# A change to a kernel

A Trainium2 kernel in raw Bass. Each change is traced through the code before it is run; then its result is given, and at the end why.

## The inputs

From the reference program:

~~~python
D_MODEL = 1024
BATCH = 1
SEQ = 256
DEPTH = 2
CHUNK = 64
N_MIXERS = 3
ROPE_THETA = 500000.0
EPS = 1e-6
NEG = -1e30
SWA_HEADS = 16
SWA_KV_HEADS = 2
SWA_HEAD_DIM = 64
SWA_WINDOW = 128
SWA_WINDOW_CHUNKS = SWA_WINDOW // CHUNK
SWA_ROT_DIM = SWA_HEAD_DIM // 4
SWA_QKV_DIM = (SWA_HEADS + 2 * SWA_KV_HEADS) * SWA_HEAD_DIM
SSM_D_INNER = 2 * D_MODEL
SSM_HEAD_DIM = 64
SSM_HEADS = SSM_D_INNER // SSM_HEAD_DIM
SSM_GROUPS = 8
SSM_STATE = 128
SSM_CONV = 4
SSM_BLOCK = CHUNK
SSM_CONV_DIM = SSM_D_INNER + 2 * SSM_GROUPS * SSM_STATE
SSM_IN_DIM = SSM_D_INNER + SSM_CONV_DIM + SSM_HEADS
MLA_HEADS = 16
MLA_Q_RANK = 768
MLA_KV_RANK = 256
MLA_NOPE_DIM = 64
MLA_ROPE_DIM = 32
MLA_V_DIM = 64
MLA_Q_BLOCK = 128
MLA_DOWN_DIM = MLA_Q_RANK + MLA_KV_RANK + MLA_ROPE_DIM
D_FF = 3584
N_EXPERTS = 8
TOP_K = 2
kernel_name = 'hybrid_swa_ssd_mla_moe_trunk'
~~~

The reference program's inputs, by name, type and shape:

~~~text
x: float32 [1, 256, 1024]
positions: int32 [1, 256]
ln_mix: float32 [2, 1024]
ln_ffn: float32 [2, 1024]
ln_final: float32 [1024]
swa_w_qkv: float32 [1, 1024, 1280]
swa_b_qkv: float32 [1, 1280]
swa_sinks: float32 [1, 16]
swa_w_o: float32 [1, 1024, 1024]
ssm_w_in: float32 [1, 1024, 6176]
ssm_conv_w: float32 [1, 4, 4096]
ssm_conv_b: float32 [1, 4096]
ssm_dt_bias: float32 [1, 32]
ssm_a_log: float32 [1, 32]
ssm_d: float32 [1, 32]
ssm_norm: float32 [1, 2048]
ssm_w_out: float32 [1, 2048, 1024]
mla_w_down: float32 [0, 1024, 1056]
mla_q_norm: float32 [0, 768]
mla_kv_norm: float32 [0, 256]
mla_w_uq: float32 [0, 768, 1536]
mla_w_ukv: float32 [0, 256, 2048]
mla_w_o: float32 [0, 1024, 1024]
ffn_w_gu: float32 [1, 1024, 7168]
ffn_w_down: float32 [1, 3584, 1024]
moe_w_router: float32 [1, 1024, 8]
moe_w_gu: float32 [1, 8, 1024, 7168]
moe_w_down: float32 [1, 8, 3584, 1024]
~~~

## The kernel

This version passes the check below. Parts that the changes do not touch are left out, as marked.

~~~python
import math
from contextlib import ExitStack
import numpy as np
import concourse.bass as bass
from concourse import mybir
ALU = mybir.AluOpType
ACT = mybir.ActivationFunctionType
F32 = mybir.dt.float32
F32R = mybir.dt.float32r
I32 = mybir.dt.int32
AXX = mybir.AxisListType.X
AXXY = mybir.AxisListType.XY
P = 128
T = 256
TT = T // P
D = 1024
KD = D // P
EPS = 1e-6
CH = 64
HEADS, KV, HD = 16, 2, 64
PAIRS = HEADS // 2
QKV = (HEADS + 2 * KV) * HD
ROT = HD // 4
NF = ROT // 2
THETA = 500000.0
FF = 3584
KF = FF // P
NJ = FF // 512
WIDE = [2] * (NJ // 2) + [NJ % 2]
FIRST = [8 * j for j in range(len(WIDE))]
ALIGN = 512
DI = 2 * D
KI = DI // P
G, REP, N = 8, 4, 128
SH = G * REP
CONV = 4
CT = (DI + 2 * G * N) // P
E = 8
RING = 6
SPLIT = 3
AHEAD = 3
HI = 6
LEAD = 4
FAR = 4096.0
SLOT = 2048
LAYER_CHUNKS = 6 * NJ
def build(nc, x, positions, ln_mix, ln_ffn, ln_final, swa_w_qkv, swa_b_qkv, swa_sinks, swa_w_o,
          ssm_w_in, ssm_conv_w, ssm_conv_b, ssm_dt_bias, ssm_a_log, ssm_d, ssm_norm, ssm_w_out,
          ffn_w_gu, ffn_w_down, moe_w_router, moe_w_gu, moe_w_down, out):
    ctx = ExitStack()
    def sb(name, shape, dt=F32):
        align = ALIGN if math.prod(shape[1:]) >= ALIGN // 4 else 32
        return ctx.enter_context(nc.sbuf_tensor(name, shape, dt, align_bytes=align))
    def sem(name):
        return ctx.enter_context(nc.semaphore(name))
    with ctx:
        def block_of(w, k0, k, a, n):
            return w.rearrange("(k p) n -> p k n", p=P)[:, k0:k0 + k, a:a + n]
        def halves(w, a, n):
            return [[(block_of(w, k0, 4, a, n), 4, 0, n)] for k0 in (0, 4)]
        B0, C0 = DI + DI, DI + DI + G * N
        stream = []
        for a, n in ((1024, 256), (0, 512), (512, 512)):
            stream += halves(swa_w_qkv[0], a, n)
        for half in range(2):
            for a in (0, 512):
                stream.append(halves(swa_w_o[0], a, 512)[half])
        for j in range(NJ):
            stream += halves(ffn_w_gu[0], j * 512, 512) + halves(ffn_w_gu[0], FF + j * 512, 512)
        for c in range(KF // 2):
            stream.append([(block_of(ffn_w_down[0], 2 * c, 2, 0, D), 2, 0, D)])
        for a in range(0, DI, 512):
            stream += halves(ssm_w_in[0], a, 512)
        for g in range(G):
            for k0 in (0, 4):
                stream.append([(block_of(ssm_w_in[0], k0, 4, DI + 256 * g, 256), 4, 0, 256),
                               (block_of(ssm_w_in[0], k0, 4, B0 + 128 * g, 128), 4, 256, 128),
                               (block_of(ssm_w_in[0], k0, 4, C0 + 128 * g, 128), 4, 384, 128)])
        for c in range(KI // 2):
            stream.append([(block_of(ssm_w_out[0], 2 * c, 2, 0, D), 2, 0, D)])
        QKV0, WO0, FGU0 = 0, 6, 10
        FDN0 = FGU0 + 4 * NJ
        Z0 = FDN0 + KF // 2
        GR0, SO0, MOE0 = Z0 + 8, Z0 + 8 + 2 * G, Z0 + 8 + 2 * G + KI // 2
        assert len(stream) == MOE0 and MOE0 % RING == 0 and LAYER_CHUNKS % RING == 0
        def phase(**shapes):
            with ExitStack() as held:
                return [held.enter_context(nc.sbuf_tensor(name, [P, *s[0]], s[1], align_bytes=ALIGN))[:]
                        for name, s in shapes.items()]
        ring = sb("ring", [P, RING, SLOT])
        w_lo = sb("w_lo", [P, SPLIT, SLOT], F32R)
        _, hT, hT_hi, hT_lo = phase(w_hi_dense=((SPLIT, SLOT), F32R), hT=((KD, T), F32), hT_hi=((KD, T), F32R),
                                    hT_lo=((KD, T), F32R))
        _, decay_mov, decay_stat, after, ident_r = phase(
            w_hi_again=((SPLIT, SLOT), F32R), decay_mov=((TT, REP, P), F32R), decay_stat=((2, 3, P), F32R),
            after=((P,), F32R), ident_r=((P,), F32R))
        w_hi = sb("w_hi", [P, HI, SLOT], F32R)
        slot_loaded = [sem(f"slot_loaded{r}") for r in range(RING)]
        hi_ready = sem("hi_ready")
        lo_ready = sem("lo_ready")
        chunk_used = sem("chunk_used")
        def loads_until(n):
            return sum(16 * len(stream[m]) for m in range(n % RING, n + 1, RING))
        slot_base = [loads_until(MOE0 - RING + r) for r in range(RING)]
        def chunk(n, w, depth=SPLIT):
            return tuple(v[:, n % d, 0:SLOT // w * w].rearrange("p (k n) -> p k n", n=w)
                         for v, d in ((w_hi, depth), (w_lo, SPLIT)))
        h = sb("h", [P, TT, D])
        xs = sb("xs", [P, TT, D])
# ... lines 110 to 142 left out
        xg_rows = nc.dram_tensor("xg_rows", (2 * E + 2, P, D), F32).ap()
        y_rows = nc.dram_tensor("y_rows", (2 * E, P, D), F32).ap()
# ... lines 145 to 155 left out
        S_BANKS = {(0, 0): (1, 2), (0, 1): (3, 0), (1, 0): (4, 5), (1, 1): (6, 7)}
        O_BANK = {(0, 0): 1, (0, 1): 3, (1, 0): 4, (1, 1): 6}
# ... lines 158 to 163 left out
        XC = xs[:].rearrange("p t (a b) -> p (t a b)", b=T).rearrange("p (s a b) -> p s a b", s=2, b=T)
# ... lines 165 to 174 left out
        bank = [ctx.enter_context(nc.psum_tensor(f"bank{i}", [P, 512], F32)) for i in range(8)]
        FIRST_AT = [(2, 0), (2, 1), (3, 0), (3, 1), (4, 0), (4, 1), (5, 0), (6, 0)]
# ... lines 177 to 180 left out
        def of_part(t, q, part):
            return sm[:, t, q].rearrange("p (a x i) -> p x a i", a=2, x=2)[:, part]
        def inv_of(q):
            return st[:, q, 6:8]
        def gu_chunk(c):
            k, n = (2, 1024) if c < 24 else (4, 512)
            gu, q = (c // 4 % 2, c % 4) if c < 24 else (c // 2 % 2, c % 2)
            return k * q, k, gu * FF + c // 8 * 1024, n
        def place_of(head):
            return (head % 2) * PAIRS + head // 2
        x0_loaded, x1_loaded, ident_ready, gains0_loaded, gains0_T = map(
            sem, ("x0_loaded", "x1_loaded", "ident_ready", "gains0_loaded", "gains0_T"))
        gains0_sb, inv_ready = sem("gains0_sb"), sem("inv_ready")
        pos_loaded, vec_loaded, bc_loaded, bias_loaded, dtw_loaded = map(
            sem, ("pos_loaded", "vec_loaded", "bc_loaded", "bias_loaded", "dtw_loaded"))
        const_ready, vec_T, vec_sb = map(sem, ("const_ready", "vec_T", "vec_sb"))
        sq_done, var_done, sqrt_done, xs_done, xT_mm, hT_done, h_done = map(
            sem, ("sq_done", "var_done", "sqrt_done", "xs_done", "xT_mm", "hT_done", "h_done"))
        angle_done, trig_done, qkv_mm, qkv_sb, rope_done, qkT_mm, qkT_sb, s_mm, sm_sub, sm_exp = map(
            sem, ("angle_done", "trig_done", "qkv_mm", "qkv_sb", "rope_done", "qkT_mm", "qkT_sb", "s_mm",
                  "sm_sub", "sm_exp"))
        p_ready, pT_mm, pT_sb, o_mm, o_sb, wo_mm = map(
            sem, ("p_ready", "pT_mm", "pT_sb", "o_mm", "o_sb", "wo_mm"))
        fd_first, hn_done, hn_hi, hn_lo, inv_mm = map(sem, ("fd_first", "hn_done", "hn_hi", "hn_lo", "inv_mm"))
        f_gate, f_up, f_silu, f_h, f_T, f_Tsb = map(
            sem, ("f_gate", "f_up", "f_silu", "f_h", "f_T", "f_Tsb"))
        c_dt, c_nabs, c_e, c_u1, c_ln, c_ea, c_dtA, c_acol, c_z, c_zs = map(
            sem, ("c_dt", "c_nabs", "c_e", "c_u1", "c_ln", "c_ea", "c_dtA", "c_acol", "c_z", "c_zs"))
        c_sums, c_sumsT, c_parts, c_stat, c_abx, c_exp0 = map(
            sem, ("c_sums", "c_sumsT", "c_parts", "c_stat", "c_abx", "c_exp0"))
        c_proj, c_u, c_pad, c_conv, c_xc, c_xT, c_cb, c_abc, c_xd, c_exp, c_m, c_y, c_yadd = map(
            sem, ("c_proj", "c_u", "c_pad", "c_conv", "c_xc", "c_xT", "c_cb", "c_abc", "c_xd",
                  "c_exp", "c_m", "c_y", "c_yadd"))
        c_gated, c_sq, c_var, c_sqrt, c_yT, c_yTsb = map(
            sem, ("c_gated", "c_sq", "c_var", "c_sqrt", "c_yT", "c_yTsb"))
        r_logit, r_max, r_exp, r_sel, r_cnt, r_passes, r_slots = map(
            sem, ("r_logit", "r_max", "r_exp", "r_sel", "r_cnt", "r_passes", "r_slots"))
        rwg_ready, column_ready, so_first, raw_T, r_mm, r_sb, sel_ready, first_mm, first_hi = map(
            sem, ("rwg_ready", "column_ready", "so_first", "raw_T", "r_mm", "r_sb", "sel_ready", "first_mm", "first_hi"))
        last_ready, last_T, last_sb, y_left, y_right, back_mm, h_final, sq_final, y_added = map(
            sem, ("last_ready", "last_T", "last_sb", "y_left", "y_right", "back_mm", "h_final", "sq_final",
                  "y_added"))
        rows_ready, rows_sent, xg_loaded, xg_T, xg_hi, xg_lo = map(
            sem, ("rows_ready", "rows_sent", "xg_loaded", "xg_T", "xg_hi", "xg_lo"))
        m_silu, m_h, m_T, m_This, m_Tsb, m_y, m_ysb, y_stored, y_got_in = map(
            sem, ("m_silu", "m_h", "m_T", "m_This", "m_Tsb", "m_y", "m_ysb", "y_stored", "y_got_in"))
        y_free, zeros_ready, rows_cleared = map(sem, ("y_free", "zeros_ready", "rows_cleared"))
        out_ready, out_stored = map(sem, ("out_ready", "out_stored"))
        ffn_gain_loaded, gain_loaded = map(sem, ("ffn_gain_loaded", "gain_loaded"))
        hT_his, hT_los, o_los, f_This, c_yThi = map(sem, ("hT_his", "hT_los", "o_los", "f_This", "c_yThi"))
        block = ctx.enter_context(nc.Block())
        @block.sync
        def _(sp):
            sp.dma_start(gains0[0:16, :], ln_mix.rearrange("l (k p) -> (l k) p", p=P)).then_inc(gains0_loaded, 16)
            for n, pieces in enumerate(stream):
                if n >= RING:
                    sp.wait_ge(lo_ready, n - RING + 1)
                for src, k, a, w in pieces:
                    width = sum(p[3] for p in pieces)
                    dst = ring[:, n % RING, 0:k * width].rearrange("p (k n) -> p k n", n=width)
                    sp.dma_start(dst[:, :, a:a + w], src).then_inc(slot_loaded[n % RING], 16)
            def experts_chunks(at, e, a, b):
                for c in range(a, b):
                    sp.wait_ge(lo_ready, at * LAYER_CHUNKS + (MOE0 + c - RING + 1))
                    if c < 4 * NJ:
                        k0, k, a, n = gu_chunk(c)
                        src = block_of(moe_w_gu[0, e], k0, k, a, n)
                    else:
                        n = D
                        src = block_of(moe_w_down[0, e], 2 * (c - 4 * NJ), 2, 0, D)
                    dst = ring[:, c % RING, :].rearrange("p (k n) -> p k n", n=n)
                    sp.dma_start(dst, src).then_inc(slot_loaded[c % RING], 16)
            experts_chunks(0, 0, 0, RING)
            sp.wait_ge(r_passes, 1)
            last = sp.value_load(last_i[0:1, 0:1], min_val=E - 1, max_val=2 * E - 1)
            with sp.Fori(0, last, E) as first:
                with sp.Fori(0, E - 1) as e:
                    experts_chunks(first + e, e, RING, LAYER_CHUNKS)
                    experts_chunks(first + e + 1, e + 1, 0, RING)
                experts_chunks(first + (E - 1), E - 1, RING, LAYER_CHUNKS)
                experts_chunks(first + E, 0, 0, RING)
            for t in range(TT):
                sp.wait_ge(out_ready, t + 1)
                sp.dma_start(out[0, t * P:(t + 1) * P], xs[:, t]).then_inc(out_stored, 16)
            sp.wait_ge(out_stored, 16 * TT)
        @block.gpsimd
        def _(pool_e):
            pool_e.memset(ident[:], 0.0)
            pool_e.drain()
            pool_e.affine_select(out=ident[:], in_=ident[:], compare_op=ALU.not_equal, fill=1.0, base=0,
                                 pattern=[[-1, P]], channel_multiplier=1).then_inc(ident_ready, 1)
            pool_e.memset(zeros[:], 0.0).then_inc(zeros_ready, 1)
            pool_e.memset(masked[:], -1e30)
            pool_e.memset(tri[:], 1.0)
            pool_e.memset(tri_lt[:], 1.0)
            pool_e.memset(ones[:], 1.0)
            pool_e.memset(jlt[:], 1.0)
            for i in range(NF):
                pool_e.memset(invf[:, i:i + 1], float(np.float32(THETA ** (-2.0 * i / ROT))))
            pool_e.iota(first_slot[:], [[0, TT], [P, E]], base=0, channel_multiplier=0,
                        allow_small_or_imprecise_dtypes=True)
            pool_e.drain()
            pool_e.affine_select(out=tri[:], in_=tri[:], compare_op=ALU.is_ge, fill=0.0, base=0,
                                 pattern=[[1, P]], channel_multiplier=-1)
            pool_e.affine_select(out=tri_lt[:], in_=tri_lt[:], compare_op=ALU.is_ge, fill=0.0, base=-1,
                                 pattern=[[1, P]], channel_multiplier=-1)
            pool_e.affine_select(out=jlt[:], in_=jlt[:], compare_op=ALU.is_ge, fill=0.0, base=-1,
                                 pattern=[[1, E], [-1, E]], channel_multiplier=0)
            pool_e.drain()
            pool_e.memset(root_table[:], 0.0).then_inc(const_ready, 1)
            pool_e.wait_ge(slot_loaded[1], 16)
            for dst, a in ((bias_kv, 1024), (bias_q0, 0), (bias_q1, 512)):
                pool_e.dma_start(dst, swa_b_qkv[0, a:a + dst.shape[-1]].partition_broadcast(P)).then_inc(bias_loaded, 16)
            for dst, src in ((sinks_in, swa_sinks), (dtb, ssm_dt_bias), (alog, ssm_a_log), (dsk, ssm_d)):
                pool_e.dma_start(dst[:], src[0].partition_broadcast(P)).then_inc(bc_loaded, 16)
            pool_e.dma_start(rw[:], moe_w_router[0].rearrange("(k p) e -> p k e", p=P)).then_inc(bc_loaded, 16)
            pool_e.dma_start(dtw[:], block_of(ssm_w_in[0], 0, KD, C0 + G * N, SH)).then_inc(dtw_loaded, 16)
            pool_e.wait_ge(zeros_ready, 1)
            pool_e.wait_ge(f_gate, 1)
            pool_e.iota(column, [[1, P]], base=-int(FAR), channel_multiplier=0,
                        allow_small_or_imprecise_dtypes=True).then_inc(column_ready, 1)
            for i in range(2 * E + 2):
                for a in range(2):
                    pool_e.dma_start(xg_rows[i][:, 512 * a:512 * (a + 1)], zeros[:]).then_inc(rows_cleared, 16)
            for i in range(E - 1, 2 * E):
                for a in range(2):
                    pool_e.dma_start(y_rows[i][:, 512 * a:512 * (a + 1)], zeros[:]).then_inc(rows_cleared, 16)
            pool_e.wait_ge(rows_cleared, 2 * (3 * E + 3) * 16)
            pool_e.wait_ge(rows_ready, TT)
            pool_e.wait_ge(r_slots, 1)
            for t in range(TT):
                for i in range(2):
                    pool_e.indirect_dma_start(xg_rows.rearrange("i p d -> (i p) d"),
                                              bass.IndirectOffsetOnAxis(slots_i[:, i, t:t + 1], 0),
                                              xs[:, t], None).then_inc(rows_sent, 16)
            pool_e.wait_ge(r_passes, 1)
            last = pool_e.value_load(last_i[0:1, 0:1], min_val=E - 1, max_val=2 * E - 1)
            pool_e.sem_inc(y_free, 1)
            with pool_e.Fori(0, last) as it:
                pool_e.wait_ge(y_stored, it * 16 + 16)
                pool_e.sem_inc(y_free, 1)
            for i in range(2):
                if i == 1:
                    pool_e.wait_ge(y_added, TT)
                for t in range(TT):
                    pool_e.indirect_dma_start(xs[:, t], None, y_rows.rearrange("i p d -> (i p) d"),
                                              bass.IndirectOffsetOnAxis(slots_i[:, i, t:t + 1], 0)
                                              ).then_inc(y_got_in, 16)
        @block.scalar
        def _(act):
            for t, loaded in enumerate((x0_loaded, x1_loaded)):
                act.dma_start(h[:, t], x[0, t * P:(t + 1) * P]).then_inc(loaded, 16)
            for a, src in ((0, ln_ffn), (16, ssm_norm), (32, ssm_conv_b)):
                rows = src.rearrange("l (k p) -> (l k) p", p=P)
                act.dma_start(vecs[a:a + rows.shape[0], :], rows).then_inc(vec_loaded, 16)
            act.dma_start(cwr, ssm_conv_w[0].rearrange("j (k p) -> (j k) p", p=P)).then_inc(vec_loaded, 16)
            for t in range(TT):
                act.dma_start(pos_i[:, t:t + 1], positions[0, t * P:(t + 1) * P].unsqueeze(1)
                              ).then_inc(pos_loaded, 16)
            def load_roots(q):
                act.activation(root_table[:, q:q + 1], ones[:, q:q + 1], ACT.Sqrt)
            def norm(q, ready, counts):
                load_roots(q)
                for t in range(TT):
                    act.wait_ge(ready, counts[t])
                    act.activation(xs[:, t, :], h[:, t, :], ACT.Square,
                                   accum_out=st[:, q, t:t + 1]).then_inc(sq_done, 1)
                act.wait_ge(var_done, q + 1)
                act.activation(st[:, q, 4:6], st[:, q, 2:4], ACT.Sqrt).then_inc(sqrt_done, 1)
            split = [0]
            def ahead(n):
                while split[0] <= min(n, MOE0 - 1):
                    m = split[0]
                    act.wait_ge(slot_loaded[m % RING], loads_until(m))
                    if m >= SPLIT:
                        act.wait_ge(chunk_used, m - SPLIT + 1)
                    w = sum(p[3] * p[1] for p in stream[m])
                    act.activation(w_hi[:, m % SPLIT, 0:w], ring[:, m % RING, 0:w], ACT.Copy).then_inc(hi_ready, 1)
                    split[0] += 1
            def square(q, t):
                act.activation(xs[:, t, :], h[:, t, :], ACT.Square, accum_out=st[:, q, t:t + 1]).then_inc(sq_done, 1)
            def norm_root(q):
                act.wait_ge(var_done, q + 1)
                act.activation(st[:, q, 4:6], st[:, q, 2:4], ACT.Sqrt).then_inc(sqrt_done, 1)
            def norm_hi(q, pieces=range(4)):
                for i in pieces:
                    act.wait_ge(hT_done, 4 * q + i + 1)
                    part = (slice(None), slice((i % 2) * 4, (i % 2) * 4 + 4), slice((i // 2) * P, (i // 2 + 1) * P))
                    act.activation(hT_hi[part], hT[part], ACT.Copy).then_inc(hT_his, 1)
            act.wait_ge(const_ready, 1)
            load_roots(0)
            act.wait_ge(x0_loaded, 16)
            square(0, 0)
            norm_hi(0, (0,))
            ahead(0)
            norm_hi(0, (1,))
            ahead(1)
            act.wait_ge(x1_loaded, 16)
            square(0, 1)
            norm_hi(0, (2, 3))
            ahead(2)
            norm_root(0)
            ahead(4)
            act.wait_ge(angle_done, 1)
            act.activation(trig[:, 3], trig[:, 2], ACT.Sin).then_inc(trig_done, 1)
            act.activation(root_table[:, 7:8], ones[:, 7:8], ACT.Exp)
            ahead(6)
            def heads_T(part):
                if part == 0:
                    act.wait_ge(qkT_mm, 1)
                    act.activation(kT.rearrange("p a (t n) -> p t a n", t=TT),
                                   bank[0][:].rearrange("p (t a n) -> p t a n", t=TT, a=KV), ACT.Copy).then_inc(qkT_sb, 1)
                for t in range(TT):
                    act.wait_ge(qkT_mm, 2 + 2 * part + t)
                    act.activation(qT[:, 4 * part:4 * part + 4, t * P:(t + 1) * P],
                                   bank[6 + t][:].rearrange("p (a b) -> p a b", b=P), ACT.Copy).then_inc(qkT_sb, 1)
            def exponentials(part, t):
                act.wait_ge(sm_sub, 2 * part + t + 1)
                act.activation(of_part(t, 2, part), of_part(t, 2, part), ACT.Exp)
                for p in range(2):
                    for i in range(4):
                        s = p * PAIRS + 4 * part + i
                        ins = act.activation(prob[:, t, s], bank[S_BANKS[part, t][p]][:, i * P:(i + 1) * P], ACT.Exp,
                                             scale=HD ** -0.5, bias=sm[:, t, 1, s:s + 1],
                                             accum_out=sm[:, t, 3, s:s + 1])
                ins.then_inc(sm_exp, 1)
            def weights_T(part, t):
                if part == 1:
                    act.wait_ge(o_mm, t + 1)
                for p in range(2):
                    act.wait_ge(pT_mm, 4 * part + 2 * t + p + 1)
                    s = p * PAIRS + 4 * t
                    act.activation(pT[:, s:s + 4, :], bank[S_BANKS[part, t][p]][:].rearrange("p (a b) -> p a b", b=P),
                                   ACT.Copy).then_inc(pT_sb, 1)
            def heads_out(part, t):
                act.wait_ge(o_mm, 2 * part + t + 1)
                act.activation(oT_hi[:, 4 * part:4 * part + 4, t * P:(t + 1) * P],
                               bank[O_BANK[part, t]][:].rearrange("p (a b) -> p a b", b=P), ACT.Copy).then_inc(o_sb, 1)
# ... lines 419 to 447 left out
            for j in range(NJ + 1):
                for b in range(TT):
                    if j < NJ:
# ... lines 451 to 454 left out
                        act.activation(f_sg[:, b], bank[b][:], ACT.Silu, scale=inv_of(1)[:, b:b + 1]).then_inc(f_silu, 1)
                    else:
                        ahead(FDN0 + 1)
                if j >= 1:
# ... lines 459 to 496 left out
            for s in range(G + 3):
                tiles = (2 * s, 2 * s + 1, KI + s, KI + G + s)
                if s < G:
                    for i in range(2):
# ... lines 501 to 508 left out
                        act.activation(U[:, 2 * i:2 * i + 2, 3:], bank[i][:].rearrange("p (a b) -> p a b", b=T),
                                       ACT.Copy).then_inc(c_u, 1)
                    ahead(GR0 + 2 * s + (3 if s < G - 1 else 4))
                    act.wait_ge(c_conv, s + 1)
                    if s >= 2:
# ... lines 514 to 552 left out
            def ahead_e(at, a, b, depth=HI):
                for c in range(a, b):
                    act.wait_ge(slot_loaded[c % RING], at * (LAYER_CHUNKS // RING * 16)
                                + (slot_base[c % RING] + 16 * (c // RING + 1)))
                    act.wait_ge(chunk_used, at * LAYER_CHUNKS + (MOE0 + c - depth + 1))
                    act.activation(w_hi[:, c % HI], ring[:, c % RING], ACT.Copy).then_inc(hi_ready, 1)
            ahead_e(0, 0, 1, SPLIT)
            load_roots(3)
# ... lines 561 to 579 left out
            act.wait_ge(r_passes, 1)
            last = act.value_load(last_i[0:1, 0:1], min_val=E - 1, max_val=2 * E - 1)
            def rows_split(it):
                for i in range(2):
                    act.wait_ge(xg_T, it * 2 + (i + 1))
                    act.activation(xgT_hi[:, 4 * i:4 * i + 4], bank[i][:].rearrange("p (a b) -> p a b", b=P),
                                   ACT.Copy).then_inc(xg_hi, 1)
            act.sem_inc(m_ysb, 2)
            act.activation(root_table[:, 6:7], ones[:, 6:7], ACT.Silu)
            def expert(it, is_last):
                def m_hi(f):
                    act.wait_ge(m_T, it * NJ + (f + 1))
                    act.activation(m_hT_hi[:, 4 * f:4 * f + 4, :], bank[4 + f % 2][:].rearrange("p (a b) -> p a b", b=P),
                                   ACT.Copy).then_inc(m_This, 1)
                for j, wide in enumerate(WIDE):
                    up = FIRST[j] + 2 * wide
                    ahead_e(it, FIRST[j] + LEAD, up + LEAD)
                    for i in range(wide):
                        act.wait_ge(chunk_used, it * LAYER_CHUNKS + (MOE0 + up))
                        if j >= 1:
                            act.wait_ge(m_h, it * NJ + (2 * j - 2 + i + 1))
                        act.activation(m_sg[:, i], bank[i][:], ACT.Silu).then_inc(m_silu, 1)
                    ahead_e(it, up + LEAD, up + LEAD + 1)
                    if j >= 1:
                        m_hi(2 * j - 2)
                        m_hi(2 * j - 1)
                    if j == 2 and not is_last:
                        act.wait_ge(rows_sent, 16 * 2 * TT)
                        act.dma_start(xg, xg_rows[it + 1]).then_inc(xg_loaded, 16)
                    ahead_e(it, up + LEAD + 1, up + 2 * wide + LEAD)
                c = 4 * NJ + LEAD
                if is_last:
                    act.wait_ge(last_T, 1)
                    act.activation(sel_last_T, bank[0][:, 0:T].rearrange("p (t s) -> p t s", t=TT), ACT.Copy
                                   ).then_inc(last_sb, 1)
                else:
                    rows_split(it)
                ahead_e(it, c, c + 4)
                m_hi(NJ - 1)
                ahead_e(it, c + 4, LAYER_CHUNKS)
                if is_last:
                    load_roots(4)
                    act.wait_ge(m_y, it + 1)
                    act.wait_ge(y_free, it + 1)
                    act.activation(yg[:, 0:512], bank[6][:], ACT.Copy).then_inc(y_left, 1)
                    return
                ahead_e(it + 1, 0, LEAD)
                for i in range(2):
                    act.wait_ge(*((m_y, it + 1), (chunk_used, it * LAYER_CHUNKS + (MOE0 + LAYER_CHUNKS)))[i])
                    if i == 0:
                        act.wait_ge(y_free, it + 1)
                    act.activation(yg[:, 512 * i:512 * (i + 1)], bank[6 + i][:], ACT.Copy).then_inc(m_ysb, 1)
                act.wait_ge(m_ysb, it * 2 + 4)
                act.dma_start(y_rows[it], yg).then_inc(y_stored, 16)
            with act.Fori(0, last) as it:
                expert(it, False)
            act.wait_ge(rows_ready, TT)
            act.dma_start(gain_row, ln_final.partition_broadcast(P)).then_inc(gain_loaded, 16)
            expert(last, True)
            for n in range(2):
                for t in range(TT):
                    act.wait_ge(h_final, 2 * n + t + 1)
                    act.activation(xs[:, t, 512 * n:512 * (n + 1)], h[:, t, 512 * n:512 * (n + 1)], ACT.Square,
                                   accum_out=rt[:, 12, 2 * n + t:2 * n + t + 1]).then_inc(sq_final, 1)
            for r in range(RING):
                act.wait_ge(slot_loaded[r], last * (LAYER_CHUNKS // RING * 16)
                            + (slot_base[r] + LAYER_CHUNKS // RING * 16 + 16))
            act.wait_ge(var_done, 5)
            act.activation(st[:, 4, 4:6], st[:, 4, 2:4], ACT.Sqrt).then_inc(sqrt_done, 1)
        @block.tensor
        def _(pe):
            def product(o, stat, mov, start, stop):
                pe.matmul(o, stat[0], mov[0], start=start, stop=False)
                pe.matmul(o, stat[0], mov[1], start=False, stop=False)
                return pe.matmul(o, stat[1], mov[0], start=False, stop=stop)
            def part(pair, *at):
                return tuple(v[(slice(None), *at)] for v in pair)
            def have(n):
                pe.wait_ge(lo_ready, n + 1)
            hTs = (hT_hi, hT_lo)
            def turn(b, n):
                for i in range(n):
                    pe.matmul(bank[b][:, 0:P], ident[:], ident[:], start=True, stop=True)
            pe.wait_ge(ident_ready, 1)
            turn(1, 6)
            pe.wait_ge(gains0_loaded, 16)
            pe.transpose(bank[0][:, 0:16], gains0[0:16, :], ident[0:16, 0:16]).then_inc(gains0_T, 1)
            def raw_transposes(t):
                for k in range(KD):
                    ins = pe.transpose(bank[4 + 2 * t + k // 4][:, (k % 4) * P:(k % 4 + 1) * P],
                                       h[:, t, k * P:(k + 1) * P], ident[:])
                    if k % 4 == 3:
                        ins.then_inc(xT_mm, 1)
            def norm_T(q):
                for t in range(TT):
                    pe.wait_ge(xs_done, t + 1)
                    for k in range(KD):
                        ins = pe.transpose(bank[4 + 2 * t + k // 4][:, (k % 4) * P:(k % 4 + 1) * P],
                                           xs[:, t, k * P:(k + 1) * P], ident[:])
                        if k % 4 == 3:
                            ins.then_inc(xT_mm, 1)
            def half_product(n, half, t, w, stat, o, start, stop):
                wv = part(chunk(n, w), slice(0, 4))
                for k in range(4):
                    ins = product(o, part(stat, 4 * half + k, slice(t * P, (t + 1) * P)), part(wv, k),
                                  start and k == 0, stop and k == 3)
                return ins
            pe.wait_ge(x0_loaded, 16)
            raw_transposes(0)
            pe.wait_ge(x1_loaded, 16)
            raw_transposes(1)
            pe.wait_ge(gains0_sb, 1)
            turn(1, 6)
            for t in range(TT):
                for half in range(2):
                    pe.wait_ge(hT_los, 2 * t + half + 1)
                    have(QKV0 + half)
                    ins = half_product(QKV0 + half, half, t, 256, hTs, bank[t][:, 0:256], half == 0, half == 1)
                    if t == 1:
                        ins.then_inc(chunk_used, 1)
                if t == 0:
                    ins.then_inc(qkv_mm, 1)
            pe.wait_ge(vec_loaded, 4 * 16)
            pe.wait_ge(const_ready, 1)
            pe.transpose(bank[7][:, 0:64], vecs[0:64, :], ident[0:64, 0:64])
            pe.transpose(bank[7][:, P:2 * P], cwr[:], ident[:]).then_inc(vec_T, 1)
            for half in range(2):
                have(QKV0 + 2 + half)
                for t in range(TT):
                    ins = half_product(QKV0 + 2 + half, half, t, 512, hTs, bank[2 + t][:], half == 0, half == 1)
                    if t == 1 or half == 1:
                        ins.then_inc((qkv_mm, chunk_used)[t], 1)
            have(QKV0 + 4)
            half_product(QKV0 + 4, 0, 0, 512, hTs, bank[4][:], True, False)
            half_product(QKV0 + 4, 0, 1, 512, hTs, bank[5][:], True, False).then_inc(chunk_used, 1)
            def heads_T(part):
                pe.wait_ge(rope_done, part + 1)
                if part == 0:
# ... lines 718 to 721 left out
                    ins.then_inc(qkT_mm, 1)
                else:
                    pe.wait_ge(qkT_sb, 3)
                for t in range(TT):
# ... lines 726 to 731 left out
            def scores(part, t):
                pe.wait_ge(qkT_sb, 3 * part + 2 + t if part == 0 else 5)
                for p in range(2):
                    o = bank[S_BANKS[part, t][p]]
# ... lines 736 to 750 left out
            def weights_T(part, t):
                for p in range(2):
                    pe.wait_ge(p_ready, 4 * part + 2 * t + p + 1)
                    for i in range(4):
                        ins = pe.transpose(bank[S_BANKS[part, t][p]][:, i * P:(i + 1) * P],
                                           prob[:, t, p * PAIRS + 4 * part + i], ident[:])
                    ins.then_inc(pT_mm, 1)
            def values(part, t):
                pe.wait_ge(pT_sb, 4 * part + 2 * t + 2)
                for p in range(2):
                    for i in range(4):
                        kv = (2 * (4 * part + i) + p) // (HEADS // KV)
                        for c in (2 * t, 2 * t + 1):
                            v = (vmid[:, kv * HD:(kv + 1) * HD] if c == 2 else
                                 qkv[:, t, (HEADS + KV + kv) * HD:(HEADS + KV + kv + 1) * HD])
                            ins = pe.matmul(bank[O_BANK[part, t]][p * HD:(p + 1) * HD, i * P + (c % 2) * CH:
# ... lines 767 to 771 left out
            def wo(half, n, t):
                have(WO0 + 2 * half + n)
                pe.wait_ge(o_los, 2 * half + t + 1)
                return half_product(WO0 + 2 * half + n, half, t, 512, oTs, bank[2 * t + n][:], half == 0, half == 1)
# ... lines 776 to 802 left out
            def times_1024(n, stat, outs, done):
                for half in range(2):
                    have(n + half)
                    for t in range(TT):
                        ins = half_product(n + half, half, t, 512, stat, outs[t], half == 0, half == 1)
                        if t == 1 or half == 1:
                            ins.then_inc((done, chunk_used)[t], 1)
            def first_1024(n, stat, outs, done, at, between):
                for t in range(TT):
                    for half in range(2):
                        have(n + half)
                        pe.wait_ge(hT_los, at + 2 * t + half + 1)
                        ins = half_product(n + half, half, t, 512, stat, outs[t], half == 0, half == 1)
                        if t == 1:
                            ins.then_inc(chunk_used, 1)
                        if (t, half) == (0, 0):
                            between()
                    if t == 0:
                        ins.then_inc(done, 1)
            def second_tile():
                pe.wait_ge(h_done, 4)
                raw_transposes(1)
            first_1024(FGU0, hTs, [bank[0][:], bank[1][:]], f_gate, 4, second_tile)
            def f_transposes(j):
                for b in range(TT):
                    pe.wait_ge(f_h, 2 * j + b + 1)
                    if j >= 1:
                        pe.wait_ge(f_Tsb, 2 * (j - 1) + b + 1)
                    for a in range(4):
                        ins = pe.transpose(bank[4 + b][:, a * P:(a + 1) * P], f_hh[:, b, a * P:(a + 1) * P],
                                           ident[:])
                    ins.then_inc(f_T, 1)
# ... lines 835 to 867 left out
            def second_tile():
                pe.wait_ge(h_done, 8)
                raw_transposes(1)
# ... lines 871 to 899 left out
            def y_transposes(g):
                pe.wait_ge(c_gated, g + 1)
                if g >= 1:
                    pe.wait_ge(c_yTsb, 2 * g)
                for k in range(2):
                    for t in range(TT):
                        ins = pe.transpose(bank[7][:, k * T + t * P:k * T + (t + 1) * P],
                                           y[:, g, t, k * P:(k + 1) * P], ident[:])
                ins.then_inc(c_yT, 1)
            def out_product(c, tiles=range(TT)):
                pe.wait_ge(c_yTsb, 2 * c + 2)
                return times_rows(SO0, (yT_hi, yT_lo), c, KI, tiles)
            def cross_decay(g):
                pe.wait_ge(c_exp0, 2 * g + 1)
                pe.matmul(bank[4][:], decay_stat[:, g % 2, 2], decay_mov[:, 1], start=True, stop=True).then_inc(c_abx, 1)
            for s in range(G + 2):
# ... lines 916 to 956 left out
                if 0 <= g < G:
                    if g >= 1:
                        pe.wait_ge(c_exp, g)
                    else:
                        pe.wait_ge(c_zs, 8)
                    pe.wait_ge(c_stat, g + 1)
# ... lines 963 to 975 left out
                    B_, C_ = XC[:, g % 2, 2], XC[:, g % 2, 3]
# ... lines 977 to 1028 left out
            pe.wait_ge(r_passes, 1)
            last = pe.value_load(last_i[0:1, 0:1], min_val=E - 1, max_val=2 * E - 1)
            def rows_transposed(it):
                pe.wait_ge(xg_loaded, it * 16 + 16)
                for k in range(KD):
                    ins = pe.transpose(bank[k // 4][:, (k % 4) * P:(k % 4 + 1) * P], xg[:, k * P:(k + 1) * P], ident[:])
                    if k % 4 == 3:
                        ins.then_inc(xg_T, 1)
            def expert(it, is_last):
                def have_e(c):
                    pe.wait_ge(lo_ready, it * LAYER_CHUNKS + (MOE0 + c + 1))
                def m_transposes(f):
                    pe.wait_ge(m_h, it * NJ + (f + 1))
                    if f >= 2:
                        pe.wait_ge(m_Tsb, it * NJ + (f - 1))
                    for a in range(4):
                        ins = pe.transpose(bank[4 + f % 2][:, a * P:(a + 1) * P], m_hh[:, f % 2, a * P:(a + 1) * P],
                                           ident[:])
                    ins.then_inc(m_T, 1)
                pe.wait_ge(xg_lo, it * 2 + 2)
                for j, wide in enumerate(WIDE):
                    chunks, k_tiles = 2 * wide, 4 // wide
                    for gu in range(2):
                        if j >= 1:
                            pe.wait_ge((m_silu, m_h)[gu], it * NJ + 2 * j)
                        for q in range(chunks):
                            c = FIRST[j] + gu * chunks + q
                            have_e(c)
                            wv = chunk(c, 512 * wide, HI)
                            for i in range(wide):
                                for k in range(k_tiles):
                                    ins = product(bank[2 * gu + i][:], part((xgT_hi, xgT_lo), k_tiles * q + k),
                                                  part(wv, k, slice(512 * i, 512 * (i + 1))), q == 0 and k == 0,
                                                  q == chunks - 1 and k == k_tiles - 1)
                            ins.then_inc(chunk_used, 1)
                        if gu == 0 and j >= 1:
                            m_transposes(2 * j - 2)
                            m_transposes(2 * j - 1)
                pe.wait_ge(m_silu, it * NJ + NJ)
                if is_last:
                    pe.wait_ge(last_ready, 1)
                    for t in range(TT):
                        ins = pe.transpose(bank[0][:, t * P:(t + 1) * P], sel_last[:, t], ident[:])
                    ins.then_inc(last_T, 1)
                else:
                    rows_transposed(it)
                pe.wait_ge(m_ysb, it * 2 + 2)
                for c in range(2 * NJ):
                    if c == 4:
                        m_transposes(NJ - 1)
                    have_e(4 * NJ + c)
                    wv = chunk(4 * NJ + c, D, HI)
                    pe.wait_ge(m_Tsb, it * NJ + (c // 2 + 1))
                    for k in range(2):
                        for i in range(2):
                            ins = product(bank[6 + i][:], part((m_hT_hi, m_hT_lo), 2 * c + k),
                                          part(wv, k, slice(512 * i, 512 * (i + 1))), c == 0 and k == 0,
                                          c == 2 * NJ - 1 and k == 1)
                            if c == 2 * NJ - 1 and k == 1 and i == 0:
                                ins.then_inc(m_y, 1)
                    ins.then_inc(chunk_used, 1)
            with pe.Fori(0, last) as it:
                expert(it, False)
            expert(last, True)
            pe.wait_ge(last_sb, 1)
            for n in range(2):
# ... lines 1095 to 1099 left out
        def _(dve):
            def variance(n, src, var):
                dve.tensor_scalar(src[:, 2:4], src[:, 0:2], 1.0 / n, EPS, ALU.mult, ALU.add).then_inc(var, 1)
            def root(q, n, src, var, rooted, v_inc, rooted_at):
                variance(n, src, var)
                return inverse(src, rooted, rooted_at)
# ... lines 1106 to 1137 left out
            def norm_lo(q, i):
                dve.wait_ge(hT_his, 4 * q + i + 1)
                part = (slice(None), slice((i % 2) * 4, (i % 2) * 4 + 4), slice((i // 2) * P, (i // 2 + 1) * P))
                dve.tensor_tensor(hT_lo[part], hT[part], hT_hi[part].bitcast(F32), ALU.subtract).then_inc(hT_los, 1)
            split = [0]
            def ahead(n):
                while split[0] <= min(n, MOE0 - 1):
                    m = split[0]
                    dve.wait_ge(hi_ready, m + 1)
                    w = sum(p[3] * p[1] for p in stream[m])
                    dve.tensor_tensor(w_lo[:, m % SPLIT, 0:w], ring[:, m % RING, 0:w],
                                      w_hi[:, m % SPLIT, 0:w].bitcast(F32), ALU.subtract).then_inc(lo_ready, 1)
                    split[0] += 1
            def piece(i):
                return (slice(None), slice((i % 2) * 4, (i % 2) * 4 + 4), slice((i // 2) * P, (i // 2 + 1) * P))
            def raw_gain(q, i, gain_at):
                dve.wait_ge(xT_mm, 4 * q + i + 1)
                k = gain_at + 4 * (i % 2)
                dve.tensor_tensor(hT[piece(i)], bank[4 + i][:].rearrange("p (a b) -> p a b", b=P),
                                  vT[:, k:k + 4].unsqueeze(2).to_broadcast([P, 4, P]), ALU.mult).then_inc(hT_done, 1)
# ... lines 1158 to 1175 left out
            def biased(t, a, w, o, bias):
                dve.scalar_tensor_tensor(qkv[:, t, a:a + w], o, inv[:, t:t + 1], bias, ALU.mult, ALU.add)
# ... lines 1178 to 1200 left out
            for bits in (5, 13, 21, 60):
                part = float(np.float32(left)) if bits == 60 else math.floor(left * 2.0 ** bits) / 2.0 ** bits
                left -= part
                dve.scalar_tensor_tensor(trig[:, 2], trig[:, 1], -part, src, ALU.mult, ALU.add)
# ... lines 1205 to 1246 left out
            def largest(part, t):
                for p in range(2):
                    dve.wait_ge(s_mm, 4 * part + 2 * t + p + 1)
                    s = p * PAIRS + 4 * part
                    dve.tensor_reduce(sm[:, t, 0, s:s + 4],
                                      bank[S_BANKS[part, t][p]][:].rearrange("p (a b) -> p a b", b=P), AXX, ALU.max)
                less = sinks[:].rearrange("p (a x i) -> p x a i", a=2, x=2)[:, part]
                dve.drain()
                dve.scalar_tensor_tensor(of_part(t, 1, part), of_part(t, 0, part), -scale, less, ALU.mult, ALU.min)
                dve.drain()
                dve.tensor_tensor(of_part(t, 2, part), of_part(t, 1, part), less, ALU.subtract).then_inc(sm_sub, 1)
            def normed(part, t):
                dve.wait_ge(sm_exp, 2 * part + t + 1)
                dve.tensor_tensor(of_part(t, 3, part), of_part(t, 3, part), of_part(t, 2, part), ALU.add)
                dve.drain()
                dve.reciprocal(of_part(t, 3, part), of_part(t, 3, part))
                dve.drain()
                for p in range(2):
                    s = p * PAIRS + 4 * part
                    dve.tensor_tensor(prob[:, t, s:s + 4], prob[:, t, s:s + 4],
                                      sm[:, t, 3, s:s + 4].unsqueeze(2).to_broadcast([P, 4, P]),
                                      ALU.mult).then_inc(p_ready, 1)
            def out_lo(part, t):
                dve.wait_ge(o_sb, 2 * part + t + 1)
                at = (slice(None), slice(4 * part, 4 * part + 4), slice(t * P, (t + 1) * P))
                dve.tensor_tensor(oT_lo[at], bank[O_BANK[part, t]][:].rearrange("p (a b) -> p a b", b=P),
                                  oT_hi[at].bitcast(F32), ALU.subtract).then_inc(o_los, 1)
# ... lines 1274 to 1295 left out
            def residual(t, n, ready):
                dve.wait_ge(*ready)
                hh = h[:, t, 512 * n:512 * (n + 1)]
                dve.tensor_tensor(hh, hh, bank[2 * t + n][:], ALU.add).then_inc(h_done, 1)
# ... lines 1300 to 1325 left out
            def f_lo(j):
                for b in range(TT):
                    dve.wait_ge(f_This, 2 * j + b + 1)
                    part = (slice(None), slice(4 * j, 4 * j + 4), slice(b * P, (b + 1) * P))
                    dve.tensor_tensor(f_hT_lo[part], bank[4 + b][:].rearrange("p (a b) -> p a b", b=P),
                                      f_hT_hi[part].bitcast(F32), ALU.subtract).then_inc(f_Tsb, 1)
# ... lines 1332 to 1441 left out
            for s in range(G + 3):
                if s < G:
# ... lines 1444 to 1450 left out
                    ins.then_inc(c_conv, 1)
                    ahead(GR0 + 2 * s + (3 if s < G - 1 else 4))
                if s >= G:
                    ahead(SO0 + 2 * (s - G + 1))
# ... lines 1455 to 1500 left out
            def ahead_e(at, a, b):
                for c in range(a, b):
                    dve.wait_ge(hi_ready, at * LAYER_CHUNKS + (MOE0 + c + 1))
                    dve.wait_ge(chunk_used, at * LAYER_CHUNKS + (MOE0 + c - SPLIT + 1))
                    dve.tensor_tensor(w_lo[:, c % SPLIT], ring[:, c % RING], w_hi[:, c % HI].bitcast(F32),
                                      ALU.subtract).then_inc(lo_ready, 1)
            ahead_e(0, 0, 1)
            for t in range(TT):
# ... lines 1509 to 1580 left out
            dve.wait_ge(r_passes, 1)
            last = dve.value_load(last_i[0:1, 0:1], min_val=E - 1, max_val=2 * E - 1)
            def shares():
                dve.wait_ge(r_exp, 1)
# ... lines 1585 to 1593 left out
                dve.tensor_scalar(rt[:, 9, 2:3], rt[:, 9, 1:2], float(P), (E - 1) * P + FAR, ALU.mult, ALU.add)
                dve.drain()
                dve.tensor_tensor(gates[:], gates[:], rt[:, 8, 0:TT].unsqueeze(1).to_broadcast([P, 2, TT]), ALU.mult)
                dve.tensor_scalar(rt[:, 14, 0:TT], r3[6][:, :, E - 1], rt[:, 9, 2:3], None, ALU.subtract)
                dve.drain()
                for t in range(TT):
                    ins = dve.tensor_scalar(sel_last[:, t], column, rt[:, 14, t:t + 1], rt[:, 13, t:t + 1],
                                            ALU.is_equal, ALU.mult)
                ins.then_inc(last_ready, 1)
            def rows_added(i, t):
                dve.wait_ge(y_got_in, 16 * TT * (i + 1))
                dve.scalar_tensor_tensor(h[:, t], xs[:, t], gates[:, i, t:t + 1], h[:, t], ALU.mult,
                                         ALU.add).then_inc(y_added, 1)
            def rows_split(it):
                for i in range(2):
                    dve.wait_ge(xg_hi, it * 2 + (i + 1))
                    dve.tensor_tensor(xgT_lo[:, 4 * i:4 * i + 4], bank[i][:].rearrange("p (a b) -> p a b", b=P),
                                      xgT_hi[:, 4 * i:4 * i + 4].bitcast(F32), ALU.subtract).then_inc(xg_lo, 1)
            def expert(it, is_last):
                def m_lo(f):
                    dve.wait_ge(m_This, it * NJ + (f + 1))
                    dve.tensor_tensor(m_hT_lo[:, 4 * f:4 * f + 4, :],
                                      bank[4 + f % 2][:].rearrange("p (a b) -> p a b", b=P),
                                      m_hT_hi[:, 4 * f:4 * f + 4, :].bitcast(F32), ALU.subtract).then_inc(m_Tsb, 1)
                def hidden(j):
                    for i in range(WIDE[j]):
                        f = 2 * j + i
                        dve.wait_ge(chunk_used, it * LAYER_CHUNKS + (MOE0 + FIRST[j] + 4 * WIDE[j]))
                        dve.wait_ge(m_silu, it * NJ + (f + 1))
                        if f >= 2:
                            dve.wait_ge(m_T, it * NJ + (f - 1))
                        dve.tensor_tensor(m_hh[:, i], m_sg[:, i], bank[2 + i][:], ALU.mult).then_inc(m_h, 1)
                for j, wide in enumerate(WIDE):
                    up = FIRST[j] + 2 * wide
                    if j >= 1:
                        hidden(j - 1)
                    ahead_e(it, FIRST[j] + 3, up + 3)
                    if j >= 1:
                        m_lo(2 * j - 2)
                        m_lo(2 * j - 1)
                    if is_last and j == 0:
                        shares()
                    if is_last and j == 2:
                        rows_added(0, 0)
                    ahead_e(it, up + 3, up + wide + 3)
                    if is_last and j == 2:
                        rows_added(0, 1)
                    ahead_e(it, up + wide + 3, up + 2 * wide + 3)
                c = 4 * NJ + 3
                hidden(len(WIDE) - 1)
                if not is_last:
                    rows_split(it)
                ahead_e(it, c, c + 4)
                m_lo(NJ - 1)
                ahead_e(it, c + 4, c + 6)
                if is_last:
                    rows_added(1, 0)
                ahead_e(it, c + 6, c + 8)
                if is_last:
                    rows_added(1, 1)
                ahead_e(it, c + 8, LAYER_CHUNKS)
                if not is_last:
                    ahead_e(it + 1, 0, AHEAD)
            with dve.Fori(0, last) as it:
                expert(it, False)
            expert(last, True)
            dve.wait_ge(chunk_used, last * LAYER_CHUNKS + (MOE0 + LAYER_CHUNKS))
            dve.tensor_copy(yg[:, 512:1024], bank[7][:]).then_inc(y_right, 1)
            for n in range(2):
                for t in range(TT):
                    dve.wait_ge(back_mm, 2 * n + t + 1)
                    hh = h[:, t, 512 * n:512 * (n + 1)]
                    dve.tensor_tensor(hh, hh, bank[2 * n + t][:], ALU.add).then_inc(h_final, 1)
            dve.wait_ge(sq_final, 4)
            dve.tensor_tensor(st[:, 4, 0:2], rt[:, 12, 0:2], rt[:, 12, 2:4], ALU.add)
            dve.drain()
            i = root(4, D, st[:, 4], var_done, sqrt_done, 1, 5)
            dve.wait_ge(gain_loaded, 16)
            for t in range(TT):
                dve.scalar_tensor_tensor(xs[:, t], h[:, t], i[:, t:t + 1], gain_row, ALU.mult,
                                         ALU.mult).then_inc(out_ready, 1)
_INS = ["x", "positions", "ln_mix", "ln_ffn", "ln_final", "swa_w_qkv", "swa_b_qkv", "swa_sinks", "swa_w_o",
        "ssm_w_in", "ssm_conv_w", "ssm_conv_b", "ssm_dt_bias", "ssm_a_log", "ssm_d", "ssm_norm", "ssm_w_out",
        "ffn_w_gu", "ffn_w_down", "moe_w_router", "moe_w_gu", "moe_w_down"]
def kernel(**inputs):
    import concourse.bacc as bacc
    from concourse.bass_utils import run_bass_kernel_spmd
    nc = bacc.Bacc("TRN2", target_bir_lowering=False, num_devices=1)
    arrays, args = {}, {}
    for name in _INS:
        a = np.ascontiguousarray(inputs[name])
        arrays[name + "_in"] = a
        args[name] = nc.dram_tensor(name + "_in", a.shape, mybir.dt.from_np(a.dtype), kind="ExternalInput").ap()
    args["out"] = nc.dram_tensor("out", (1, T, D), F32, kind="ExternalOutput").ap()
    build(nc, **args)
    got = run_bass_kernel_spmd(nc, [arrays], core_ids=[0])
    return got.results[0]["out"]
~~~

## The check

Each version is built for the chip and then run in the instruction-level simulator with its race detector on. The run must end, and the outputs must be finite and agree with the reference within bounds. A version can fail by a data race, a semaphore race, a deadlock, NaN or inf, wrong values, a read of memory that it has not written, or a refusal by the build. The simulator fills memory that was never written with NaN and refuses most reads of bytes that still belong to an earlier tile.

## Change 1, to the kernel above

~~~diff
--- before.py
+++ after.py
@@ -40,6 +40,7 @@
 SPLIT = 3
 AHEAD = 3
 HI = 6
+FIRST_LOADS = RING + 2
 LEAD = 4
 FAR = 4096.0
 SLOT = 2048
@@ -250,15 +251,15 @@
                         src = block_of(moe_w_down[0, e], 2 * (c - 4 * NJ), 2, 0, D)
                     dst = ring[:, c % RING, :].rearrange("p (k n) -> p k n", n=n)
                     sp.dma_start(dst, src).then_inc(slot_loaded[c % RING], 16)
-            experts_chunks(0, 0, 0, RING)
+            experts_chunks(0, 0, 0, FIRST_LOADS)
             sp.wait_ge(r_passes, 1)
             last = sp.value_load(last_i[0:1, 0:1], min_val=E - 1, max_val=2 * E - 1)
             with sp.Fori(0, last, E) as first:
                 with sp.Fori(0, E - 1) as e:
-                    experts_chunks(first + e, e, RING, LAYER_CHUNKS)
-                    experts_chunks(first + e + 1, e + 1, 0, RING)
-                experts_chunks(first + (E - 1), E - 1, RING, LAYER_CHUNKS)
-                experts_chunks(first + E, 0, 0, RING)
+                    experts_chunks(first + e, e, FIRST_LOADS, LAYER_CHUNKS)
+                    experts_chunks(first + e + 1, e + 1, 0, FIRST_LOADS)
+                experts_chunks(first + (E - 1), E - 1, FIRST_LOADS, LAYER_CHUNKS)
+                experts_chunks(first + E, 0, 0, FIRST_LOADS)
             for t in range(TT):
                 sp.wait_ge(out_ready, t + 1)
                 sp.dma_start(out[0, t * P:(t + 1) * P], xs[:, t]).then_inc(out_stored, 16)
@@ -643,7 +644,7 @@
                                    accum_out=rt[:, 12, 2 * n + t:2 * n + t + 1]).then_inc(sq_final, 1)
             for r in range(RING):
                 act.wait_ge(slot_loaded[r], last * (LAYER_CHUNKS // RING * 16)
-                            + (slot_base[r] + LAYER_CHUNKS // RING * 16 + 16))
+                            + (slot_base[r] + LAYER_CHUNKS // RING * 16 + (32 if r < FIRST_LOADS - RING else 16)))
             act.wait_ge(var_done, 5)
             act.activation(st[:, 4, 4:6], st[:, 4, 2:4], ACT.Sqrt).then_inc(sqrt_done, 1)
         @block.tensor
@@ -1657,6 +1658,10 @@
             with dve.Fori(0, last) as it:
                 expert(it, False)
             expert(last, True)
+            for r in range(FIRST_LOADS - RING):
+                dve.wait_ge(slot_loaded[r], last * (LAYER_CHUNKS // RING * 16)
+                            + (slot_base[r] + LAYER_CHUNKS // RING * 16 + 16))
+                dve.sem_inc(lo_ready, 1)
             dve.wait_ge(chunk_used, last * LAYER_CHUNKS + (MOE0 + LAYER_CHUNKS))
             dve.tensor_copy(yg[:, 512:1024], bank[7][:]).then_inc(y_right, 1)
             for n in range(2):
~~~

### Trace

1. The diff, hunk by hunk.
 - Constants: `FIRST_LOADS = RING + 2` = 8.
 - `sync` block: the split between "first loads" and "rest" of each expert moves from chunk 6 to chunk 8. This touches `ring`, `slot_loaded`, and waits on `lo_ready`.
 - `scalar` tail: the final `slot_loaded[r]` target becomes +32 for r = 0, 1 and stays +16 for r = 2..5.
 - Vector tail: after `expert(last, True)`, for r = 0, 1, a wait on `slot_loaded[r]` is followed by `dve.sem_inc(lo_ready, 1)`.

2. Numbers. NJ = 7, so LAYER_CHUNKS = 42. FGU0 = 10, FDN0 = 38, Z0 = 52, GR0 = 60, SO0 = 76 and MOE0 = 84. Each expert gives every ring slot 42/6 = 7 loads, which is 112 on its semaphore. Chunk c of pass `at` waits for `lo_ready >= 42*at + 84 + c - 5`.

3. Does the early part of `sync` still get through? `experts_chunks(0, 0, 0, 8)` now adds c = 6, waiting for 85, and c = 7, waiting for 86, both ahead of `sp.wait_ge(r_passes, 1)`. The vector engine gives 85 through `ahead_e(0, 0, 1)`. Chunks 1 and 2 must also be split before the loop, because `expert` starts at `FIRST[0] + 3`; that call lies in left-out lines 1509 to 1580. Nothing between the printed `r_passes` wait and `dve.Fori` splits them. Chunk 1 needs only its own load, issued at `lo_ready >= 80`, and earlier uses. The scalar counterpart is likewise in left-out lines 561 to 579. No printed line makes either depend on the `sync` engine passing `r_passes`, so no cycle is visible.

4. Is slot 0 overwritten too early by c = 6? The wait for 85 is met by the lo split of chunk 0. That split waited on `hi_ready`, which the scalar engine's read of the same slot increments. Both readers of the slot are finished. The next count on `slot_loaded[0]` starts only after the scalar wait for the previous one was met, so two loads in flight do not share that count.

5. The loops. With first = 0 the order is pass 0 chunks 8..41, pass 1 chunks 0..7, and so on to pass 7 chunks 8..41, then pass 8 chunks 0..7. In the middle, pass 3 c = 7 waits for 126 + 84 + 2 = 212, which is the lo split of pass 3 chunk 1, the slot's former occupant. `gu_chunk(6)` and `gu_chunk(7)` take the c < 24 branch, as they did before. Across first = 0 to 8, pass 8 continues at chunk 8 with no gap or repeat. Only the place of the loop boundary moved.

6. The last trip, with last = 7. The real splits end at `lo_ready` = 84 + 336 = 420. The trailing loads of pass 8 wait for 415, 416, 417, 418, 419, 420 (c = 0..5), then 421 and 422 (c = 6, 7). No split produces 421 or 422; the two new `sem_inc` instructions supply them. Is there a cycle? The wait for r = 0 needs only trailing c = 0, which needs 415, the split of chunk 36. The wait for r = 1 needs c = 1, at 416. All 42 splits stand earlier in the vector stream, so the hang closes.

7. The scalar tail. Slot 0 receives `slot_base + 112*last + 112 + 32` by c = 6, and slot 1 the same by c = 7. The others receive +16. All loads are covered, and the counts agree with the new expression. The last = 15 case shifts every term by 8 passes.

8. Do the two trailing loads of slot 0 overlap in memory? Load c = 6 needs 421. If all 420 real increments come first, 421 follows the wait on `slot_loaded[0]`, so c = 0 has landed. The same holds for slot 1 through 422. That argument assumes the manual increment is counted after every real one.

9. Is that assumption ordered? The last vector instructions of `expert(last, True)` are `ahead_e(it, c + 8, LAYER_CHUNKS)` with c = 31, splitting chunks 39, 40 and 41. Each ends in `.then_inc(lo_ready, 1)` on a `tensor_tensor`. Next come `dve.wait_ge(slot_loaded[0], ...)` and `dve.sem_inc(lo_ready, 1)`, with no drain between. The Trainium skill's "PSUM — Partial Sum Buffer" page lists semaphore operations as sequencer-only. It says the sequencer waits only for earlier instructions to be dispatched, so an increment standing after engine work is no completion signal. `dve.drain()` is the form that waits, and it is absent here.

10. Can the new waits close it? The r = 0 target is met by trailing load c = 0, issued at 415, when chunk 36 is split. Nothing makes that load finish after the splits of chunks 37..41. The r = 1 target follows from 416. Neither wait covers chunk 41, whose split may still be queued or running. Thus with 419 real increments, `sem_inc` can make 420 while chunk 41 is unfinished. With 418, two manual increments can make 420.

11. What does an early count reach? In the last pass, PE's `have_e(41)` waits for 378 − 84 + 84 + 42 = 420, that is `7*42 + 84 + 42`. It could then read `w_lo[:, 41 % 3]` before the split has written it. `sync` c = 5 also waits for 420 and refills ring slot 5, which chunk 41's split reads. The middle expression in this step's sum is only 378 + 42 = 420; the final form is the one that counts. PE's other waits in that loop do not save it: `m_Tsb` and `chunk_used` concern other data and the earlier chunks.

12. Is an existing `sem_inc` in the same position? `act.sem_inc(m_ysb, 2)` stands before the activations that raise `m_ysb`, after a register load, so its increments come first. `pool_e.sem_inc(y_free, 1)` is that semaphore's only kind of increment. The new case is different: sequencer increments follow unfinished engine increments on one semaphore. How the builder lowers `sem_inc` is not printed, which leaves doubt whether it is held behind the vector pipeline.

13. Weighing. Load order, counts, slot reuse and termination all close. The open place is `lo_ready` near 420: a wait there can be met either by the split of chunk 41 or by an unordered manual increment. The data hazards on `w_lo` and ring slot 5 follow from it, so the semaphore race ranks first. The forecast is a semaphore race, with a pass possible if the increment is kept in engine order.

Verdict before the run: it fails with a semaphore race (chance of passing: 42 in 100).

### Result

The version failed with a semaphore race.

~~~text
SemaphoreRace: DVE (I-8747) increments semaphore 107:lo_ready from 420 to 421 and is not ordered after SP (I-792)'s wait for it >= 418, which can be met by DVE (I-8731) (incremented it to 418) and also by this update: on hardware the wait may pass after either.
~~~

## Trying a fix

Steps 9 and 10 found this fault: DVE (I-8747) is the first `dve.sem_inc(lo_ready, 1)`, 420 to 421. SP (I-792)'s wait for 418 is trailing c = 3, and the manual increment follows neither that wait nor the split DVE (I-8731). Its order after all splits is missing.

~~~diff
--- before.py
+++ after.py
@@ -1659,4 +1659,5 @@
                 expert(it, False)
             expert(last, True)
+            dve.wait_ge(lo_ready, last * LAYER_CHUNKS + (MOE0 + LAYER_CHUNKS))
             for r in range(FIRST_LOADS - RING):
                 dve.wait_ge(slot_loaded[r], last * (LAYER_CHUNKS // RING * 16)
~~~

The vector engine now waits for 7*42 + 84 + 42 = 420, which only completed splits can supply, so 421 and 422 are ordered after every increment that SP's waits up to 420 and PE's last wait count. All splits stand earlier in its stream, so no cycle forms. The remaining risk is the order between the two manual increments, or a fault on `slot_loaded[0]` or `slot_loaded[1]`; each slot's second trailing load follows the vector wait, so this looks small. Chance of passing: 91 in 100.

The patched version passed the check.

The pass confirms the added order: both manual increments now follow all the splits, so the patch cures the fault. The whole change is kept, though the version was not run on a chip. The existing wait on `chunk_used`, moved above the loop, would serve too, since PE raises its last count only after `have_e(41)`; no run tested that place.

## Why change 1 failed

Where every increment is 1, as on `lo_ready` here, an increment that a wait did not count is safe only when ordered after that wait or after the increments the wait counted. The rule is the checker's; the PSUM page of the Trainium skill supports it, since sequencer instructions await only dispatch. Before the change only splits on one in-order engine raised `lo_ready`, so each count named one split. By that page a chip can be harmed: an early count lets PE read `w_lo[:, 2]`, or SP refill ring slot 5, too soon.

The trace in hindsight. The forecast was right, and steps 9 and 10 decided it by placing a sequencer increment behind unfinished splits. The doubt in step 12 about how `sem_inc` is lowered is settled as far as the checker goes: it does not treat the increment as held behind the vector pipeline.

Step 11 is false in one phrase: "PE's other waits in that loop" include "`chunk_used`". PE's `expert` never waits on it; the loop only has `ins.then_inc(chunk_used, 1)`.

Steps 11 and 13 follow the waits for 420, while the message names a lower one. The trace missed a bound: chunk 41's split waits for `chunk_used` 294 + 84 + 39 = 417, which PE reaches only after `lo_ready` 417. So only the splits of chunks 39, 40 and 41 can be outstanding, and 418 is the lowest count not yet proven.

Step 3 rests partly on left-out lines for the splits of chunks 1 and 2; the patched version, which keeps those early loads, runs through.

To carry over. When an increment is added to a semaphore that other instructions also raise, check that it is ordered, for each wait that does not count it, after that wait or after the increments that the wait counts. For a manual `sem_inc` behind engine instructions, a place later in the queue does not prove their increments complete, so find the lowest count not yet proven; a wait on an earlier load covers only the counts that load needed.
